# A change to a kernel

A Trainium2 kernel in raw Bass. Each change is traced through the code before it is run; then its result is given, and at the end why.

## The inputs

From the reference program:

~~~python
D_MODEL = 1024
BATCH = 1
SEQ = 512
DEPTH = 1
CHUNK = 64
EPS = 1e-6
NEG = -1e30
SWA_HEADS = 8
SWA_KV_HEADS = 2
SWA_HEAD_DIM = 64
SWA_WINDOW = 128
SWA_WINDOW_CHUNKS = SWA_WINDOW // CHUNK
MLA_HEADS = 8
MLA_Q_RANK = 256
MLA_KV_RANK = 128
MLA_NOPE_DIM = 64
MLA_ROPE_DIM = 32
MLA_V_DIM = 64
MLA_Q_BLOCK = 128
ROPE_THETA = 10000.0
SWA_Q_COLS = SWA_HEADS * SWA_HEAD_DIM
SWA_KV_COLS = SWA_KV_HEADS * SWA_HEAD_DIM
IN_COLS = SWA_Q_COLS + 2 * SWA_KV_COLS + MLA_Q_RANK + MLA_KV_RANK + MLA_ROPE_DIM
D_MIX = SWA_HEADS * SWA_HEAD_DIM + MLA_HEADS * MLA_V_DIM
PEER_HEADS = 8
PEER_N_KEYS = 128
PEER_N_EXPERTS = PEER_N_KEYS * PEER_N_KEYS
PEER_KEY_DIM = 128
PEER_TOPK = 16
PEER_TOKEN_BLOCK = 128
kernel_name = "hybrid_swa_mla_peer_adaln_block"
_drawn_inputs = setup_inputs
def setup_inputs(seed: int = 0) -> dict:
    key = jax.random.key(seed)
    ks = jax.random.split(key, 24)
    f32 = jnp.float32
    L = DEPTH
    def nrm(k, shape, scale):
        return jax.random.normal(k, shape, f32) * scale
    def gain(k, shape):
        return 1.0 + 0.05 * jax.random.normal(k, shape, f32)
    x = jax.random.normal(ks[0], (BATCH, SEQ, D_MODEL), f32)
    c = jax.random.normal(ks[1], (BATCH, D_MODEL), f32)
    positions = (jnp.arange(SEQ, dtype=jnp.int32)[None, :]
                 + jax.random.randint(ks[2], (BATCH, 1), 0, 1024, dtype=jnp.int32))
    return {
        'x': x,
        'c': c,
        'positions': positions,
        'w_ada': nrm(ks[3], (L, D_MODEL, 6 * D_MODEL), 0.5 * D_MODEL ** -0.5),
        'b_ada': nrm(ks[4], (L, 6 * D_MODEL), 0.02),
        'norm1_g': gain(ks[5], (L, D_MODEL)),
        'norm2_g': gain(ks[6], (L, D_MODEL)),
        'w_in': nrm(ks[7], (L, D_MODEL, IN_COLS), D_MODEL ** -0.5),
        'swa_q_norm': gain(ks[8], (L, SWA_HEAD_DIM)),
        'swa_k_norm': gain(ks[9], (L, SWA_HEAD_DIM)),
        'swa_sinks': nrm(ks[10], (L, SWA_HEADS), 1.0),
        'mla_q_a_norm': gain(ks[11], (L, MLA_Q_RANK)),
        'mla_kv_a_norm': gain(ks[12], (L, MLA_KV_RANK)),
        'mla_w_uq': nrm(ks[13], (L, MLA_Q_RANK, MLA_HEADS * (MLA_NOPE_DIM + MLA_ROPE_DIM)), MLA_Q_RANK ** -0.5),
        'mla_w_ukv': nrm(ks[14], (L, MLA_KV_RANK, MLA_HEADS * (MLA_NOPE_DIM + MLA_V_DIM)), MLA_KV_RANK ** -0.5),
        'mla_q_norm': gain(ks[15], (L, MLA_NOPE_DIM + MLA_ROPE_DIM)),
        'mla_k_norm': gain(ks[16], (L, MLA_NOPE_DIM + MLA_ROPE_DIM)),
        'w_out': nrm(ks[17], (L, D_MIX, D_MODEL), D_MIX ** -0.5),
        'peer_w_query': nrm(ks[18], (L, D_MODEL, PEER_HEADS * PEER_KEY_DIM), D_MODEL ** -0.5),
        'peer_sub_keys': nrm(ks[19], (L, PEER_HEADS, 2, PEER_N_KEYS, PEER_KEY_DIM // 2), (PEER_KEY_DIM // 2) ** -0.5),
        'peer_u': nrm(ks[20], (L, PEER_N_EXPERTS, D_MODEL), D_MODEL ** -0.5),
        'peer_v': nrm(ks[21], (L, PEER_N_EXPERTS, D_MODEL), PEER_HEADS ** -0.5),
    }
def setup_inputs(seed=0):
    import zlib
    import numpy as np
    out = dict(_drawn_inputs(seed))
    spreads = {}
    factors = {'norm1_g': 4.591,
     'swa_q_norm': 6.842,
     'swa_k_norm': 7.026,
     'mla_q_a_norm': 8.0,
     'mla_kv_a_norm': 4.289,
     'mla_q_norm': 8.0,
     'mla_k_norm': 8.0,
     'norm2_g': 5.47}
    for name, (base, spread) in spreads.items():
        noise = np.random.default_rng([zlib.crc32(name.encode()), seed]).standard_normal(out[name].shape)
        drawn = base * np.exp(spread * noise) if base else spread * noise
        out[name] = __import__('jax').numpy.asarray(drawn.astype(out[name].dtype))
    for name, factor in factors.items():
        out[name] = (out[name] * factor).astype(out[name].dtype)
    return out
~~~

## The kernel

This version passes the check below. Parts that the changes do not touch are left out, as marked.

~~~python
import concourse.bass as bass
from concourse import mybir
from concourse.alu_op_type import AluOpType as ALU
from contextlib import ExitStack
F32 = mybir.dt.float32
F32R = mybir.dt.float32r
I32 = mybir.dt.int32
U32 = mybir.dt.uint32
ACT = mybir.ActivationFunctionType
X = mybir.AxisListType.X
P = 128
D = 1024
T = 512
KD = D // P
# ... lines 15 to 19 left out
MH, NOPE, ROPE, VD = 8, 64, 32, 64
QK = NOPE + ROPE
# ... lines 22 to 29 left out
PH, NK, KTOP, PD = 8, 128, 16, 64
NT = NK
HB = 4
CH = 512
# ... lines 34 to 37 left out
XR = P // XT
TD = ND * P - XT
SLOTS = PH * KTOP
SU = SLOTS + SLOTS // XR
S0, SEARCH, BUILD, GP, GB = 11, 17, P // (2 * HB), 16, 4
NROWS = 7
# ... lines 44 to 50 left out
def build(nc, xT, c, positions, position_cols, w_ada, b_ada, norm1_g, norm2_g, w_in, swa_q_norm, swa_k_norm,
# ... lines 52 to 54 left out
    with ctx:
        def sem(name):
            return ctx.enter_context(nc.semaphore(name))
        BASE = 16512
        END = 229344
        def region(start, entries):
            out, at = [], start
# ... lines 62 to 69 left out
        (res, ident, ones, iota, cT, b_cols, ada, g1, g2, gs, eps, spent), at0 = region(BASE, [
            ("res", [P, KD, T], F32),
            ("ident", [P, P], F32), ("ones", [P, P], F32), ("iota", [P, P], F32),
            ("cT", [P, KD], F32), ("b_cols", [P, 6 * KD], F32), ("ada", [P, 6 * KD], F32),
            ("g1", [P, KD], F32), ("g2", [P, KD], F32), ("gs", [P, KD], F32), ("eps", [P, 1], F32), ("spent", [P, 3], F32)])
        ring, at1 = region(at0, [(f"ring{i}", [P, KD, CH], F32) for i in range(3)])
        (hT,), at2 = region(at1, [("hT", [P, KD, T], F32)])
        (oT,), _ = region(at1, [("oT", [P, KD, T], F32)])
        (m_late,), _ = region(at0, [("m_late", [P, 2, 2 * MH, QK], F32)])
        (wlo0, whi0, wlo2), _ = region(at0, [("wlo0", [P, KD, CH], F32R), ("whi0", [P, KD, CH], F32R), ("wlo2", [P, KD, CH], F32R)])
        (oTlo,), _ = region(at1, [("oTlo", [P, KD, T], F32R)])
# ... lines 81 to 96 left out
        accs = m2[:].rearrange("p a h d -> p (a h d)")[:, 1024:2048].rearrange("p (a c) -> p a c", a=2)
# ... lines 98 to 111 left out
        (qpT,), _ = region(at1, [("qpT", [P, PH, T], F32)])
        (h2hi, h2lo), at3 = region(at2, [("h2hi", [P, KD, T], F32R), ("h2lo", [P, KD, T], F32R)])
        (y_more,), _ = region(at2, [("y_more", [P, D], F32)])
        (h2T,), at_h = region(at3, [("h2T", [P, KD, T], F32)])
        (skT, rstd2), at_h = region(at_h, [("skT", [P, PH, NK], F32), ("rstd2", [P, T], F32)])
        (whi1,), _ = region(at_h, [("whi1", [P, KD, CH], F32R)])
        (oThi,), _ = region(at2, [("oThi", [P, KD, T], F32R)])
        (sout0, sout1), at_h = region(at_h, [("sout0", [P, 2 * PH, NK], F32), ("sout1", [P, 2 * PH, NK], F32)])
        (sout2,), _ = region(at0, [("sout2", [P, 2 * PH, NK], F32)])
# ... lines 121 to 132 left out
        (wS, E, Ef, E2, wg, aa, cc, spread), at_t = region(at_t, [
            ("wS", [P, P], F32), ("E", [P, SLOTS], U32), ("Ef", [P, SLOTS], F32), ("E2", [P, SU - SLOTS], U32),
            ("wg", [P, SU], F32), ("aa", [P, SU], F32), ("cc", [P, SU], F32), ("spread", [P, XT], F32)])
# ... lines 136 to 142 left out
        row_res, _ = region(BASE, [(f"row_res{b}", [P, D], F32) for b in range(4)])
        x_part = rows[0]
        rows = [t[:] for t in rows + row_res]
        (late,), at_l = region(END - KD * CH * 4, [("late", [P, KD, CH], F32)])
# ... lines 147 to 153 left out
        assert at5 <= at_t - 2 * SLOTS * 4 - 4 * (3 * SU + 2 * XT)
        ps = ctx.enter_context(nc.psum_tensor("ps", [P, 8, 512], F32))
        ada_ps = ps[:, 7, 0:6 * KD]
        abf = ps[:, 1, 0:2 * SLOTS].rearrange("p (a h k) -> p a h k", a=2, h=PH)
        gates = nc.dram_tensor("gates", (ND - 1, P, NT, P), F32).ap()
        gelus = nc.dram_tensor("gelus", (NT, P, TD), F32).ap()
        x1 = nc.dram_tensor("x1", (P, KD, T), F32).ap()
        more = nc.dram_tensor("more", (2, XT, SLOTS), F32).ap()
# ... lines 162 to 166 left out
        chunk_in = [sem(f"chunk_in{i}") for i in range(6)]
# ... lines 168 to 172 left out
        ms1 = sem("ms1")
        eps_ready = sem("eps_ready")
        sd1 = sem("sd1")
        ada_done = sem("ada_done")
        ada_read = sem("ada_read")
# ... lines 178 to 183 stand in the diff
        z_sb = sem("z_sb")
        z_stat = sem("z_stat")
        z_var = sem("z_var")
        z_sd = sem("z_sd")
        zn_ready = sem("zn_ready")
# ... lines 189 to 244 left out
        s_in = sem("s_in")
        s_free = sem("s_free")
        eq_ready = sem("eq_ready")
        x_cols = sem("x_cols")
        x_tok_ready = sem("x_tok_ready")
        e_ready = sem("e_ready")
        x1_out = sem("x1_out")
        x1_in = sem("x1_in")
        more_ready = sem("more_ready")
        more_out = sem("more_out")
        more_in = sem("more_in")
        spread_ready = sem("spread_ready")
        row_in = [sem(f"row_in{b}") for b in range(NROWS)]
        row_used = sem("row_used")
        aa_gelu = sem("aa_gelu")
        cc_ready = sem("cc_ready")
# ... lines 261 to 272 left out
        y_ps = sem("y_ps")
        y_sb = sem("y_sb")
# ... lines 275 to 278 left out
        weights_of = {"ada": w_ada, "in": w_in, "out": w_out, "query": peer_w_query}
        chunks, slot, place, uses = [], [], {}, [0] * 6
        for kind, j, at in (("ada", 2, 0), ("ada", 3, 1), ("ada", 0, 3), ("ada", 1, 4), ("in", 1, 2), ("in", 2, 0), ("in", 0, 1),
                            ("ada", 4, 3), ("ada", 5, 4), ("ada", 8, 3), ("ada", 9, 4), ("out", 0, 2), ("out", 1, 0),
                            ("ada", 6, 5), ("ada", 7, 5), ("query", 0, 2), ("query", 1, 0), ("ada", 10, 5), ("ada", 11, 5)):
            place[kind, j] = len(chunks)
            chunks.append((kind, weights_of[kind], j, min(CH, weights_of[kind].shape[1] - j * CH)))
            slot.append((at, uses[at]))
            uses[at] += 1
        ada_order = [j for kind, _, j, _ in chunks if kind == "ada"]
        direct = [ada_order[1], ada_order[3]]
        prepared = [j for j in ada_order if j not in direct]
        def acc(j):
            return (accs_late if j in (6, 7, 10, 11) else accs)[:, prepared.index(j) % 2, :]
        def ada_at(col):
# ... lines 294 to 299 stand in the diff
        def chunk(n):
            at = slot[n][0]
            return ring[at][:] if at < 3 else spare[at - 3]
        NSMALL = 11
        units = [("s", b, None, g) for b in range(TT) for g in range(SG)] + \
# ... lines 305 to 325 left out
        def z_bank(q):
            return q % 6 if q < 2 * TT else 6
        build_at = {p: S0 + (p - 1) * (SEARCH + BUILD) + SEARCH for p in range(1, TT)}
        search_at = {p: build_at[p] - SEARCH for p in range(1, TT)}
        search_at[0] = 0
# ... lines 331 to 337 stand in the diff
        for p in range(1, TT):
# ... lines 339 to 348 stand in the diff
            return (p - 1) * 2 * BUILD + 2 * i + half
        NGROUPS = 2 * sum(steps_of.values())
        def dense(of, k):
            return of[:, k, 0:TD]
        def gathered(of):
# ... lines 354 to 358 left out
        def _(sp):
            def load_chunk(n):
                at, before = slot[n]
                if before:
                    sp.wait_ge(chunk_used[at], before)
                _, w, j, cols = chunks[n]
                sp.dma_start(chunk(n)[:, :, 0:cols],
                             w[:, j * CH:j * CH + cols].rearrange("(k p) n -> p k n", p=P)).then_inc(chunk_in[at], 16)
            sp.dma_start(cT[:], c).then_inc(c_in, 16)
            sp.dma_start(res[:], xT).then_inc(x_in, 16)
            load_chunk(0)
            load_chunk(1)
            for n in range(2, place["out", 1]):
                load_chunk(n)
            sp.wait_ge(mt_ps, 4 * TT)
            load_chunk(place["out", 1])
            sp.wait_ge(o_sb, NU)
            for n in range(place["ada", 6], place["ada", 10]):
                load_chunk(n)
            sp.wait_ge(mix_ps, KD)
            sp.dma_start(skT[:], sub_keys).then_inc(sk_in, 16)
            def load_tile(m):
                if 3 <= m < NT + 3:
                    sp.wait_ge(u_lo, m - 2)
                elif m >= NT + 3:
                    sp.wait_ge(v_lo, m - NT - 2)
                src = u_tiles[m] if m < NT else v_tiles[m - NT]
                sp.dma_start(raw[m % 3][:], src).then_inc(t_in[m % 3], 16)
# ... lines 387 to 391 left out
            sp.wait_ge(x1_ready, KD)
            sp.dma_start(x1, res[:]).then_inc(x1_out, 16)
            for p in range(1, TT):
                sp.wait_ge(s_copied, p + 1)
                sp.dma_start(keys[p], sout[p][:].rearrange("p a n -> p (a n)")).then_inc(s_out[p % 2], 16)
            def send_gates(p, part):
                sp.wait_ge(g_sb, p * 2 * BUILD + 2)
                part_ = slice(part * (NT // GP), (part + 1) * (NT // GP))
                sp.dma_start(gates[p - 1, :, part_, :], stage[:, part_, :]).then_inc(g_out, 16)
            def load_weights(n):
                if n >= 4:
                    sp.wait_ge(c_mul, n - 3)
                if n % GB == 0:
                    b = n // GB
                    sp.dma_start(gate[b % 2][:], gates[:, :, n:n + GB, :].rearrange("a p i t -> p a i t")).then_inc(gate_in[b % 2], 16)
                sp.wait_ge(a_out[n % 2], 16 * (n // 2 + 2))
                sp.dma_start(act_in[n % 4][:], gelus[n]).then_inc(act_back[n % 4], 16)
            for m in range(3, NT + 2):
                load_tile(m)
                for p in range(1, TT):
                    if m == (6 if p == 1 else build_at[p - 1] + 3):
                        sp.wait_ge(s_free, p)
                        sp.wait_ge(s_out[p % 2], 16 * ((p + 1) // 2))
                        sp.dma_start(s[:].rearrange("p a n -> p (a n)"), keys[p]).then_inc(s_in, 16)
# ... lines 416 to 418 left out
                if m == build_at[TT - 1] + 6:
                    sp.wait_ge(more_ready, 1)
                    sp.dma_start(more[0], Ef[P - XT:P, :]).then_inc(more_out, 16)
                    sp.dma_start(more[1], IJW[P - XT:P, 2, :, :].rearrange("p h k -> p (h k)")).then_inc(more_out, 16)
                if m == build_at[TT - 1] + 8:
                    sp.wait_ge(more_out, 32)
                    sp.dma_start(E2[:].bitcast(F32), more[0].rearrange("t (r k) -> (t r) k", r=XR)).then_inc(more_in, 16)
                    sp.dma_start(wg[:, SLOTS:SU], more[1].rearrange("t (r k) -> (t r) k", r=XR)).then_inc(more_in, 16)
                if m == tail_at + 4:
                    sp.wait_ge(oh_used, NGROUPS + 2)
                    sp.wait_ge(g_out, 16 * GP * (ND - 1))
                    for n in range(4):
                        load_weights(n)
            for n in range(NT):
                if n + 2 < NT:
# ... lines 434 to 443 stand in the diff
        def _(pool):
            nc.gpsimd.memset(eps[:], EPS).then_inc(eps_ready, 1)
            nc.gpsimd.memset(ones[:], 1.0).then_inc(const, 1)
            nc.gpsimd.iota(iota[:], pattern=[[1, P]], base=0, channel_multiplier=0,
                           allow_small_or_imprecise_dtypes=True).then_inc(const, 1)
# ... lines 449 to 452 left out
            def sum_squares(out, squares, ready, done, count):
                for k in range(1, count):
# ... lines 455 to 457 left out
                    nc.gpsimd.tensor_tensor(out, squares[:, 0, :] if k == 1 else out, squares[:, k, :], ALU.add).then_inc(done, 1)
# ... lines 459 to 470 left out
            def gather(g):
                if g == 0:
                    pool.wait_ge(e_ready, 1)
                    pool.wait_ge(x_tok_ready, 1)
                    pool.wait_ge(x1_out, 16)
                if g >= NROWS:
                    pool.wait_ge(row_used, g - NROWS + 1)
# ... lines 478 to 480 left out
                at = E[:, slot_:slot_ + 1] if slot_ < SLOTS else E2[:, slot_ - SLOTS:slot_ - SLOTS + 1]
                nc.gpsimd.indirect_dma_start(rows[g % NROWS], None, table,
                                             bass.IndirectOffsetOnAxis(ap=at, axis=0)).then_inc(row_in[g % NROWS], 16)
# ... lines 484 to 490 left out
            while g < 2 * SU:
# ... lines 492 to 494 left out
        def _(act):
            steps = [0]
            def settled(ins):
                steps[0] += 1
                ins.then_inc(act_step, 1)
                act.wait_ge(act_step, steps[0])
            act.sem_inc(gelu_done, 1)
            act.sem_inc(g_sb, 2)
            for b in range(2):
                act.sem_inc(a_out[b], 16)
# ... lines 505 to 517 left out
            act.wait_ge(x_in, 16)
            for k in range(KD):
                nc.scalar.activation(hT[:, k, :], res[:, k, :], ACT.Square).then_inc(sq1, 1)
            act.wait_ge(const, 1)
            act.wait_ge(ms1, 1)
# ... lines 523 to 529 stand in the diff
                nc.scalar.activation(hT[:, k, :], hT[:, k, :], ACT.Identity, bias=ada[:, k:k + 1]).then_inc(h_ready, 1)
            act.dma_start(wuq[:], mla_w_uq.rearrange("(k p) n -> p k n", p=P)).then_inc(up_in, 16)
            act.dma_start(wukv[:], mla_w_ukv).then_inc(up_in, 16)
            def copy_z(n, tt):
                q = z_order.index(n) * TT + tt
                cols = chunks[place["in", n]][3]
                act.wait_ge(z_ps, q + 1)
                dst, src = z[:, tt, n * CH:n * CH + cols], ps[:, z_bank(q), 0:cols]
# ... lines 538 to 540 left out
                nc.scalar.activation(dst, src, ACT.Copy).then_inc(z_sb, 1)
# ... lines 542 to 562 left out
            for tt in range(TT):
                act.wait_ge(zt_ps, tt + 1)
                nc.scalar.activation(kcT[:, :, tt * P:(tt + 1) * P], ps[:, tt, :].rearrange("p (g t) -> p g t", g=4),
                                     ACT.Copy).then_inc(zt_sb, 1)
            def copy_projections(tt):
# ... lines 568 to 570 left out
                nc.scalar.activation(mq[:, 512:768], ps[:, 1, 0:256], ACT.Copy).then_inc(up_sb, 1)
                act.wait_ge(up_ps, 2 * tt + 2)
                nc.scalar.activation(kvm[:, tt, :], ps[:, 2:4, :].rearrange("p a b -> p (a b)"), ACT.Copy).then_inc(up_sb, 1)
# ... lines 574 to 585 left out
            def copy_queries(tt):
                act.wait_ge(zq_ps, tt + 1)
                nc.scalar.activation(qTs[:, :, tt * P:(tt + 1) * P], ps[:, tt, :].rearrange("p (g t) -> p g t", g=SG),
                                     ACT.Copy).then_inc(zq_sb, 1)
# ... lines 590 to 623 left out
            def exponentials(u):
                kind, b, _, _ = units[u]
# ... lines 626 to 637 left out
            def copy_pt(u):
                kind, b, _, _ = units[u]
# ... lines 640 to 643 left out
                nc.scalar.activation(pt[:, u % 2, slots_, :], ps[:, 4 + u % 2, :].rearrange("p (s q) -> p s q", q=P)[:, slots_, :],
                                     ACT.Copy).then_inc(pt_sb, 1)
            exponentials(0)
            whi, n = parts["out", 0][0], place["out", 0]
            for u in range(NU):
# ... lines 649 to 651 left out
                if u == 16:
                    act.wait_ge(chunk_in[slot[n][0]], 16 * (slot[n][1] + 1))
# ... lines 654 to 660 left out
                if 24 <= u < 24 + KD // 2:
                    nc.scalar.activation(oThi[:, u - 24, :], oT[:, u - 24, :], ACT.Copy).then_inc(o_hi, 1)
            def high_w(key):
                n = place[key]
                act.wait_ge(chunk_in[slot[n][0]], 16 * (slot[n][1] + 1))
                nc.scalar.activation(parts[key][0][:], chunk(n), ACT.Copy).then_inc(w_hi, 1)
            act.wait_ge(o_sb, NU)
            for k in range(KD // 2, KD):
                nc.scalar.activation(oThi[:, k, :], oT[:, k, :], ACT.Copy).then_inc(o_hi, 1)
            high_w(("out", 1))
            nc.scalar.activation(spent[:, 1:2], eps[:], ACT.Sqrt)
            for k in range(KD):
                act.wait_ge(x1_ready, k + 1)
                nc.scalar.activation(h2T[:, k, :], res[:, k, :], ACT.Square).then_inc(sq2, 1)
# ... lines 675 to 685 left out
            for h in range(PH):
                act.wait_ge(qp_ps, h + 1)
                nc.scalar.activation(qpT[:, h, :], ps[:, h % 4, :], ACT.Copy).then_inc(qp_sb, 1)
            def high(m):
# ... lines 690 to 692 left out
                elif m >= NT + 3:
                    act.wait_ge(y_ps, m - NT - 2)
                nc.scalar.activation(hi[m % 3][:], raw[m % 3][:], ACT.Copy).then_inc(t_hi, 1)
# ... lines 696 to 709 left out
            act.sem_inc(gelu_done, 1)
            def gelu(n):
                act.wait_ge(a_ps, n + 1)
                act.wait_ge(a_out[n % 2], 16 * (n // 2 + 1))
                nc.scalar.activation(act_out[n % 2][:], ps[:, DOT_BANKS[n % 2], 0:TD], ACT.Gelu).then_inc(gelu_done, 1)
                act.wait_ge(gelu_done, n + 3)
                act.dma_start(gelus[n], act_out[n % 2][:]).then_inc(a_out[n % 2], 16)
            def weigh_one_hot(p, i, half):
# ... lines 718 to 721 left out
                for t in range(HB):
                    col = (2 * i + half) * HB + t
                    last = nc.scalar.activation(ohW[half][:, t, :], eqI[:, half, t, :], ACT.Copy, scale=wS[:, col:col + 1])
                last.then_inc(ohw_ready, 1)
            def copy_gates(p, i, half):
                q, col = group(p, i, half), (2 * i + half) * HB
                act.wait_ge(oh_used, q + 3)
                nc.scalar.activation(stage[:, :, col:col + HB],
                                     ps[:, 2 + half, :].rearrange("p (t i) -> p i t", t=HB), ACT.Copy).then_inc(g_sb, 1)
# ... lines 731 to 733 left out
            def high_c(n):
                act.wait_ge(c_mul, n + 1)
                if n >= 4:
                    act.wait_ge(y_ps, n - 3)
                nc.scalar.activation(chi[n % 4][:], cf[n % 2][:], ACT.Copy).then_inc(c_hi, 1)
            high(2)
            for n in range(NT):
                if n >= 1:
                    high(n + 2)
                if n in building:
# ... lines 744 to 749 left out
                    if i == 0 and p >= 2:
                        act.wait_ge(g_out, 16 * GP * (p - 1))
                    for half in range(2):
                        copy_gates(p, i, half)
# ... lines 754 to 760 stand in the diff
                for p in range(TT):
                    if n == search_at[p] + (9 if p == 0 else 14):
                        weights(p)
            for n in range(NT):
# ... lines 765 to 769 left out
        def _(pe):
            def arrived(n):
                at, before = slot[n]
                pe.wait_ge(chunk_in[at], 16 * (before + 1))
            def modulation(j):
                order = prepared.index(j)
                pe.wait_ge(acc_done, order + 1)
                for q in range(CH // P):
                    col = j * (CH // P) + q
                    last = nc.tensor.matmul(ada_at(col), acc(j)[:, q * P:(q + 1) * P],
                                            ones[:, 0:1], start=True, stop=True)
                last.then_inc(ada_done, 1)
            def modulation_row(j):
# ... lines 783 to 795 stand in the diff
            pe.sem_inc(oh_used, 2)
            pe.wait_ge(const, 3)
            pe.wait_ge(c_in, 16)
            pe.wait_ge(sq1_sum, KD - 1)
            nc.tensor.matmul(ps[:, 6, :], ones[:], rstd1, start=True, stop=True).then_inc(ms1, 1)
# ... lines 801 to 806 left out
            def z_tile(n, tt):
                at = place["in", n]
                q = z_order.index(n) * TT + tt
                if tt == 0:
                    arrived(at)
# ... lines 812 to 815 left out
                cols = chunks[at][3]
                for k in range(KD):
                    if q == 0:
                        pe.wait_ge(h_ready, k + 1)
                    last = nc.tensor.matmul(ps[:, z_bank(q), 0:cols], hT[:, k, tt * P:(tt + 1) * P],
                                            chunk(at)[:, k, 0:cols], start=(k == 0), stop=(k == KD - 1))
# ... lines 822 to 824 left out
                if tt == TT - 1:
                    pe.wait_ge(z_ps, q + 1)
                    pe.sem_inc(chunk_used[slot[at][0]], 1)
# ... lines 828 to 846 left out
            def project(tt):
                cols = slice(tt * P, (tt + 1) * P)
# ... lines 849 to 898 left out
            def transposes(u):
                kind, b, _, _ = units[u]
# ... lines 901 to 964 left out
            pe.sem_inc(chunk_used[slot[place["out", 0]][0]], 1)
# ... lines 966 to 973 left out
            pe.sem_inc(chunk_used[slot[place["out", 1]][0]], 1)
# ... lines 975 to 977 left out
            nc.tensor.matmul(ps[:, 5, :], ones[:], h2T[:, KD - 1, :], start=False, stop=True).then_inc(ms2, 1)
# ... lines 979 to 982 left out
            pe.sem_inc(chunk_used[slot[place["query", 0]][0]], 1)
# ... lines 984 to 991 left out
            pe.sem_inc(chunk_used[slot[place["query", 1]][0]], 1)
# ... lines 993 to 1009 left out
            def turn_tokens(part, done):
# ... lines 1011 to 1013 left out
                else:
                    pe.wait_ge(row_used, SLOTS)
                for k in range(KD):
                    cols = slice(k * P, (k + 1) * P)
                    last = nc.tensor.transpose(x_tok[:, cols], part[:, cols], ident[:])
                last.then_inc(x_tok_ready, 1)
            def dot(n):
# ... lines 1021 to 1023 left out
                for k in range(KD):
                    cols = slice(k * P, (k + 1) * P)
# ... lines 1026 to 1043 left out
            for n in range(NT):
# ... lines 1045 to 1051 left out
                else:
                    if n == 4:
                        turn_tokens(x_part, 1)
                    if n == tail_at + 1:
                        turn_tokens(y_tok, 2)
                    dot(n)
            def mix(n):
# ... lines 1059 to 1063 left out
                for d in (1, 2, 3, 6, 7, 4, 5, 0) if n == 0 else range(KD):
                    if n == 0 and d == 7:
                        pe.wait_ge(gelu_done, NT + 1)
                    if n == 0 and d == 4:
                        pe.wait_ge(row_used, SU)
                    if n == 0 and d == 0:
                        pe.wait_ge(gelu_done, NT + 2)
                    cols = slice(d * P, (d + 1) * P)
                    out = ps[:, d, 0:TD]
                    nc.tensor.matmul(out, hi[m % 3][:, cols], chi[n % 4][:], start=(n == 0), stop=False)
                    nc.tensor.matmul(out, hi[m % 3][:, cols], clo[n % 4][:], start=False, stop=False)
                    last = nc.tensor.matmul(out, lo[m % 3][:, cols], chi[n % 4][:], start=False, stop=False)
                last.then_inc(y_ps, 1)
            for n in range(NT - 2):
# ... lines 1078 to 1084 stand in the diff
                    m = NT + n
# ... lines 1086 to 1092 stand in the diff
                nc.tensor.matmul(ps[:, d, TD:ND * P], y_more[:, cols], spread[:], start=True, stop=True).then_inc(y_ps, 1)
        @block.vector
        def _(dve):
            steps = [0]
            def settled(ins):
                steps[0] += 1
                ins.then_inc(dve_step, 1)
                dve.wait_ge(dve_step, steps[0])
            tt_ = nc.vector.tensor_tensor
# ... lines 1102 to 1104 left out
            def modulate(j):
                n = place["ada", j]
                order = prepared.index(j)
                at, before = slot[n]
                dve.wait_ge(chunk_in[at], 16 * (before + 1))
                if order >= 2:
                    dve.wait_ge(ada_done, ada_order.index(prepared[order - 2]) + 1)
                sums = acc(j)
                settled(nc.vector.tensor_scalar(sums, chunk(n)[:, 0, :], cT[:, 0:1], None, ALU.mult))
                for k in range(1, KD):
                    settled(nc.vector.scalar_tensor_tensor(out=sums, in0=chunk(n)[:, k, :], scalar=cT[:, k:k + 1],
                                                           in1=sums, op0=ALU.mult, op1=ALU.add))
                dve.sem_inc(chunk_used[at], 1)
                dve.sem_inc(acc_done, 1)
            def modulation(piece, chunks_done):
                dve.wait_ge(ada_done, chunks_done)
                cols = slice(piece * KD, (piece + 1) * KD)
                settled(tt_(ada[:, cols], ps[:, 3, cols] if piece == 0 else ada_ps[:, cols], b_cols[:, cols], ALU.add))
            dve.wait_ge(c_in, 16)
# ... lines 1124 to 1129 stand in the diff
                                                   op0=ALU.add, op1=ALU.mult))
            for k in range(KD):
                nc.vector.scalar_tensor_tensor(out=hT[:, k, :], in0=res[:, k, :], scalar=gs[:, k:k + 1], in1=rstd1,
                                               op0=ALU.mult, op1=ALU.mult).then_inc(h_scaled, 1)
                if k == 5:
                    modulation(0, 4)
                    dve.sem_inc(shift_ready, 1)
# ... lines 1137 to 1139 left out
            tt_(g_mla[0:QK, 0:1], g_mla[0:QK, 0:1], g_mla[0:QK, 1:2], ALU.mult)
            settled(tt_(g_swa[:, 0, :], g_swa[:, 0, :], g_swa[:, SH, :], ALU.mult))
# ... lines 1142 to 1146 left out
            for sc in range(2):
                settled(tt_(ang[:, :, sc, :], posqf[:].unsqueeze(2).to_broadcast([P, TT, ROPE // 2]),
                            freq[:].unsqueeze(1).to_broadcast([P, TT, ROPE // 2]), ALU.mult))
                nc.vector.tensor_scalar(turns[:, :, sc, :], ang[:, :, sc, :], 0.15915494309189535,
                                        0.25 if sc == 0 else 0.0, ALU.mult, ALU.add)
            settled(nc.vector.memset(sm[:], 0.0))
            settled(nc.vector.tensor_scalar(turns, turns, ROUND, None, ALU.add))
            settled(nc.vector.tensor_scalar(turns, turns, ROUND, None, ALU.subtract))
            for part in (PI2_A, PI2_B, PI2_C):
                settled(nc.vector.scalar_tensor_tensor(out=ang.rearrange("p t s f -> p (t s f)"),
                                                       in0=turns.rearrange("p t s f -> p (t s f)"), scalar=-part,
                                                       in1=ang.rearrange("p t s f -> p (t s f)"), op0=ALU.mult, op1=ALU.add))
            settled(nc.vector.tensor_scalar(ang[:, :, 0, :], ang[:, :, 0, :], 1.5707963267948966, None, ALU.add))
# ... lines 1160 to 1178 left out
            nc.vector.tensor_scalar(rz[:, :, SH:10], ss[:, :, SH:10], 1.0 / SD, EPS, ALU.mult, ALU.add).then_inc(z_var, 1)
# ... lines 1180 to 1190 left out
            def sum_queries(tt):
                dve.wait_ge(zq_stat, tt + 1)
                nc.vector.tensor_reduce(ss[:, tt, 0:SH], zsq_q.rearrange("p (h d) -> p h d", d=SD), X, ALU.add).then_inc(zq_summed, 1)
                dve.wait_ge(zq_summed, tt + 1)
                nc.vector.tensor_scalar(rz[:, tt, 0:SH], ss[:, tt, 0:SH], 1.0 / SD, EPS, ALU.mult, ALU.add).then_inc(z_var, 1)
            dve.wait_ge(trig_ready, 1)
            def rope(tt):
# ... lines 1198 to 1201 left out
                x1, x2 = m[:, :, NOPE:NOPE + 16], m[:, :, NOPE + 16:QK]
# ... lines 1203 to 1210 left out
                tt_(x2, t2, t0, ALU.add).then_inc(m_roped, 1)
            def sum_heads(tt):
                dve.wait_ge(m_sq, tt + 1)
                settled(nc.vector.tensor_reduce(mss[:], msq, X, ALU.add))
                nc.vector.tensor_scalar(mrz[:], mss[:], 1.0 / QK, EPS, ALU.mult, ALU.add).then_inc(m_var, 1)
            def norm_heads(tt):
# ... lines 1217 to 1219 left out
                tt_(m, m, mrz[:].unsqueeze(2).to_broadcast([P, 2 * MH, QK]), ALU.mult).then_inc(m_ready, 1)
            def norm_queries(tt):
# ... lines 1222 to 1224 left out
                tt_(zh, zh, rz[:, tt, 0:SH].unsqueeze(2).to_broadcast([P, SH, SD]), ALU.mult).then_inc(zqn_ready, 1)
# ... lines 1226 to 1263 left out
            def scale_probs(u):
                kind, b, _, _ = units[u]
# ... lines 1266 to 1273 left out
            def copy_out(u):
                kind, b, sub, j0 = units[u]
                dve.wait_ge(o_ps, u + 1)
                cols = slice(b * P, (b + 1) * P)
# ... lines 1278 to 1292 left out
            def low_w(key, count):
                dve.wait_ge(w_hi, count)
                whi, wlo = parts[key]
                tt_(wlo[:], chunk(place[key]), whi[:].bitcast(F32), ALU.subtract).then_inc(w_split, 1)
# ... lines 1297 to 1300 left out
            for k in range(KD):
                dve.wait_ge(o_hi, k + 1)
                tt_(oTlo[:, k, :], oT[:, k, :], oThi[:, k, :].bitcast(F32), ALU.subtract).then_inc(o_split, 1)
# ... lines 1304 to 1306 left out
            for m in range(KD):
                dve.wait_ge(mix_ps, m + 1)
                nc.vector.scalar_tensor_tensor(out=res[:, m, :], in0=ps[:, m % 4, :], scalar=ada[:, 2 * KD + m:2 * KD + m + 1],
                                               in1=res[:, m, :], op0=ALU.mult, op1=ALU.add).then_inc(x1_ready, 1)
# ... lines 1311 to 1316 left out
            def low_h2(k):
                dve.wait_ge(h2_hi, k + 1)
                nc.vector.scalar_tensor_tensor(out=h2lo[:, k, :], in0=h2T[:, k, :],
                                               scalar=ada[:, 3 * KD + k:3 * KD + k + 1],
                                               in1=h2hi[:, k, :].bitcast(F32), op0=ALU.add, op1=ALU.subtract).then_inc(h2_split, 1)
# ... lines 1322 to 1331 left out
            dve.sem_inc(ada_read, 1)
# ... lines 1333 to 1353 left out
            def row_dot(g):
                if g == SLOTS:
                    dve.wait_ge(x_tok_ready, 2)
                dve.wait_ge(row_in[g % NROWS], 16 * (g // NROWS + 1))
                row = rows[g % NROWS]
                nc.vector.scalar_tensor_tensor(out=row, in0=row, scalar=1.0, in1=x_tok, op0=ALU.mult, op1=ALU.mult,
                                               accum_out=aa[:, g:g + 1]).then_inc(row_used, 1)
            def search(p, pause):
# ... lines 1362 to 1366 left out
                dve.sem_inc(s_free, 1)
# ... lines 1368 to 1381 left out
                tt_(eW[:], best[:], best[:, :, 0:1].to_broadcast([P, PH, KTOP]), ALU.subtract).then_inc(best_ready, 1)
# ... lines 1383 to 1406 left out
            def one_hot(p, i, half):
                q, col = group(p, i, half), (2 * i + half) * HB
# ... lines 1409 to 1423 left out
            nc.vector.tensor_reduce(spread[:], ident[:].rearrange("p (t r) -> p t r", r=XR), X, ALU.add).then_inc(spread_ready, 1)
# ... lines 1425 to 1448 left out
            def weigh(n):
# ... lines 1450 to 1458 left out
                tt_(c[:, 0:sent].rearrange("p (a t) -> p a t", t=P), a[:, 0:sent].rearrange("p (a t) -> p a t", t=P),
                    gate[b % 2][:, :, r, :], ALU.mult)
                tt_(c[:, sent:TD], a[:, sent:TD], stage[:, n, 0:TD - sent], ALU.mult).then_inc(c_mul, 1)
            def low_c(n):
                dve.wait_ge(c_hi, n + 1)
                tt_(clo[n % 4][:], cf[n % 2][:], chi[n % 4][:].bitcast(F32), ALU.subtract).then_inc(c_lo, 1)
            def low_v(n):
                m = NT + n
                dve.wait_ge(t_hi, m + 1)
                tt_(lo[m % 3][:], raw[m % 3][:], hi[m % 3][:].bitcast(F32), ALU.subtract).then_inc(v_lo, 1)
            def row_sum(n):
                g = SU + n
                dve.wait_ge(row_in[g % NROWS], 16 * (g // NROWS + 1))
                dve.wait_ge(cc_ready, 1)
                if n == SLOTS:
                    dve.wait_ge(a_ps, NT)
                row, y = rows[g % NROWS], y_tok if n < SLOTS else y_more
                if n in (0, SLOTS):
                    nc.vector.tensor_scalar(y[:], row, cc[:, n:n + 1], None, ALU.mult).then_inc(row_used, 1)
                else:
                    dve.wait_ge(row_used, g)
                    nc.vector.scalar_tensor_tensor(out=y[:], in0=row, scalar=cc[:, n:n + 1], in1=y[:],
                                                   op0=ALU.mult, op1=ALU.add).then_inc(row_used, 1)
            dve.wait_ge(oh_used, NGROUPS + 2)
            tt_(y_tok[:].rearrange("p (k t r) -> p k t r", k=KD, r=XR), gathered_more(h2hi).bitcast(F32), gathered_more(h2lo).bitcast(F32), ALU.add)\
                .then_inc(x_cols, 1)
            for g in range(SLOTS, SU):
# ... lines 1486 to 1492 stand in the diff
            weigh(2)
            low_c(1)
            low_v(0)
            low_c(2)
            low_v(1)
            for n in range(NT):
                if n + 3 < NT:
                    weigh(n + 3)
                if n + 2 < NT:
# ... lines 1502 to 1513 stand in the diff
    import numpy as np
    import concourse.bacc as bacc
    from concourse.bass_utils import run_bass_kernel_spmd as run
    a = {n: np.asarray(v) for n, v in inputs.items()}
    def cols(v):
        return np.ascontiguousarray(v.reshape(-1, P).T)
    sent = {
        "xT": np.ascontiguousarray(a["x"][0].T.reshape(KD, P, T).transpose(1, 0, 2)),
        "c": cols(a["c"][0]),
        "positions": np.ascontiguousarray(a["positions"][0]),
        "position_cols": cols(a["positions"][0]),
        "w_ada": a["w_ada"][0], "b_ada": cols(a["b_ada"][0]),
        "norm1_g": cols(a["norm1_g"][0]), "norm2_g": cols(a["norm2_g"][0]),
# ... lines 1527 to 1546 left out
~~~

## The check

Each version is built for the chip and then run in the instruction-level simulator with its race detector on. The run must end, and the outputs must be finite and agree with the reference within bounds. A version can fail by a data race, a semaphore race, a deadlock, NaN or inf, wrong values, a read of memory that it has not written, or a refusal by the build. The simulator fills memory that was never written with NaN and refuses most reads of bytes that still belong to an earlier tile. The race detector takes semaphore waits and drains, with what follows from them, as order. Queue order serves between TensorE's matmuls and transposes, except in the row-tile case below; on another engine it does not order a compute instruction's write after an earlier compute instruction's read, whatever the distance. It also counts as data races, when nothing orders them, two engines on one PSUM bank and 32-partition quadrant, reads included; two matmuls from different row tiles of one tiling mode into one bank and quadrant; and two Pool instructions in which different Q7 cores both read or both write the same 16 partitions, the cores being counted from each operand's start partition. A wait on an engine's compute instruction covers its earlier compute instructions. Most reads of SBUF or PSUM bytes last written under another tensor's name are refused, padding included.

## Change 1, to the kernel above

~~~diff
--- before.py
+++ after.py
@@ -178,6 +178,7 @@
         ada_row = sem("ada_row")
         ada_row_sb = sem("ada_row_sb")
         shift_ready = sem("shift_ready")
+        half_done = sem("half_done")
         h_scaled = sem("h_scaled")
         h_ready = sem("h_ready")
         z_ps = sem("z_ps")
@@ -294,6 +295,8 @@
             return ps[:, 3, col:col + 1] if col < KD else ada_ps[:, col:col + 1]
         def row_ps(j):
             return ps[0:1, 4 + direct.index(j), :]
+        def row_cols(j):
+            return CH if j == direct[0] else CH // 2
         def ada_rows(j):
             at = T * (1 + direct.index(j))
             return pb[:].rearrange("p a j k -> p (a j k)")[0:1, at:at + CH]
@@ -331,7 +334,7 @@
         steps_of = {p: BUILD if p < TT - 1 else BUILD - XT // (2 * HB) for p in range(1, TT)}
         tail_at = build_at[TT - 1] + steps_of[TT - 1]
         building = {build_at[p] + i: (p, i) for p in range(1, TT) for i in range(steps_of[p])}
-        FILL, PAUSES, MORE = {1: 12, 2: 10, 3: 10}, 15, 4
+        FILL, PAUSES, EARLY, LAST = {1: 9, 2: 11, 3: 12}, 15, 4, NT - 4
         def products(i):
             return 3 if i % 5 == 3 else 2
         row_step = []
@@ -339,10 +342,13 @@
             row_step += [search_at[p] + 1 + j * PAUSES // FILL[p] for j in range(FILL[p])]
             row_step += [build_at[p] + i for i in range(steps_of[p]) for _ in range(products(i))]
         assert len(row_step) >= SLOTS
-        sums_at = [n for n in range(NT) for _ in range(2 if n % MORE == MORE - 1 else 1)][:SU]
-        more_at = tail_at + 3 + (SU - SLOTS) // 2
-        row_step = row_step[:SLOTS] + [tail_at + 2 + j // 2 for j in range(SU - SLOTS)] + [NT + n for n in sums_at]
+        sums_at = [j * LAST // (SU - EARLY) for j in range(SU - EARLY)]
+        more_at = tail_at + 2 + (SU - SLOTS) // 2
+        row_step = row_step[:SLOTS] + [tail_at + 2 + j // 2 for j in range(SU - SLOTS)] + \
+            [more_at + 1 + j // 2 for j in range(EARLY)] + [NT + n for n in sums_at]
         assert len(row_step) == 2 * SU
+        D_LAST = tuple(range(KD // 2, KD)) + tuple(range(KD // 2))
+        assert [(2 * SU - j) % NROWS for j in (7, 6)] == [5, 6]
         x_tok = ps[:, 4:6, :].rearrange("p a c -> p (a c)")
         v_rows = v_tiles.rearrange("n p d -> (n p) d")
         def group(p, i, half):
@@ -434,10 +440,13 @@
                     load_tile(NT + n + 2)
                 if n + 4 < NT:
                     load_weights(n + 4)
+            sp.wait_ge(x1_out, 16)
+            sp.wait_ge(row_used, 2 * SU - 5)
+            sp.dma_start(res[:, KD // 2:KD, :], x1[:, KD // 2:KD, :]).then_inc(x1_in, 16)
             sp.wait_ge(row_used, 2 * SU)
-            sp.dma_start(res[:], x1).then_inc(x1_in, 16)
-            for d in range(KD):
-                sp.wait_ge(y_sb, d + 1)
+            sp.dma_start(res[:, 0:KD // 2, :], x1[:, 0:KD // 2, :]).then_inc(x1_in, 16)
+            for i, d in enumerate(D_LAST):
+                sp.wait_ge(y_sb, i + 1)
                 sp.dma_start(outT[d], res[:, d, :]).then_inc(out_done, 16)
             sp.wait_ge(out_done, 16 * KD)
         @block.gpsimd
@@ -523,7 +532,7 @@
             nc.scalar.activation(rstd1, ps[:, 6, :], ACT.Sqrt, bias=eps[:], scale=1.0 / D).then_inc(sd1, 1)
             for j in direct:
                 act.wait_ge(ada_row, direct.index(j) + 1)
-                nc.scalar.activation(ada_rows(j), row_ps(j), ACT.Copy).then_inc(ada_row_sb, 1)
+                nc.scalar.activation(ada_rows(j)[:, 0:row_cols(j)], row_ps(j)[:, 0:row_cols(j)], ACT.Copy).then_inc(ada_row_sb, 1)
             act.wait_ge(shift_ready, 1)
             for k in range(KD):
                 act.wait_ge(h_scaled, k + 1)
@@ -754,7 +763,7 @@
                     continue
                 if n == more_at:
                     act.wait_ge(row_used, SU)
-                    nc.scalar.activation(cc[:], aa[:], ACT.Gelu).then_inc(aa_gelu, 1)
+                    nc.scalar.activation(ps[:, 1, 0:SU], aa[:], ACT.Gelu).then_inc(aa_gelu, 1)
                 if n >= NT - 3:
                     high_c(n - (NT - 3))
                 gelu(n)
@@ -783,13 +792,17 @@
                 n = place["ada", j]
                 arrived(n)
                 for k in range(KD):
-                    last = nc.tensor.matmul(row_ps(j), cT[:, k:k + 1], chunk(n)[:, k, :], start=(k == 0), stop=(k == KD - 1))
+                    last = nc.tensor.matmul(row_ps(j)[:, 0:row_cols(j)], cT[:, k:k + 1], chunk(n)[:, k, 0:row_cols(j)],
+                                            start=(k == 0), stop=(k == KD - 1))
                 last.then_inc(ada_row, 1)
             def modulation_turned(j):
+                if row_cols(j) < CH:
+                    pe.wait_ge(half_done, 1)
+                for q in range(row_cols(j) // P, CH // P):
+                    nc.tensor.matmul(ada_at(j * (CH // P) + q), accs[:, 0, q * P:(q + 1) * P], ones[:, 0:1], start=True, stop=True)
                 pe.wait_ge(ada_row_sb, direct.index(j) + 1)
-                for q in range(CH // P):
-                    col = j * (CH // P) + q
-                    last = nc.tensor.matmul(ada_at(col), ada_rows(j)[:, q * P:(q + 1) * P], ones[0:1, 0:1],
+                for q in range(row_cols(j) // P):
+                    last = nc.tensor.matmul(ada_at(j * (CH // P) + q), ada_rows(j)[:, q * P:(q + 1) * P], ones[0:1, 0:1],
                                             start=True, stop=True)
                 last.then_inc(ada_done, 1)
                 pe.sem_inc(chunk_used[slot[place["ada", j]][0]], 1)
@@ -1078,7 +1091,7 @@
                 mix(n)
             pe.wait_ge(v_lo, NT)
             pe.wait_ge(c_lo, NT)
-            for d in range(KD):
+            for d in D_LAST:
                 cols = slice(d * P, (d + 1) * P)
                 out = ps[:, d, 0:TD]
                 for n in range(NT - 2, NT):
@@ -1086,7 +1099,7 @@
                     nc.tensor.matmul(out, hi[m % 3][:, cols], chi[n % 4][:], start=False, stop=False)
                     nc.tensor.matmul(out, hi[m % 3][:, cols], clo[n % 4][:], start=False, stop=False)
                     nc.tensor.matmul(out, lo[m % 3][:, cols], chi[n % 4][:], start=False, stop=(n == NT - 1))
-                if d == 0:
+                if d == D_LAST[0]:
                     pe.wait_ge(row_used, 2 * SU)
                     pe.wait_ge(spread_ready, 1)
                 nc.tensor.transpose(ps[:, d, ND * P:T], y_tok[:, cols], ident[:])
@@ -1124,6 +1137,19 @@
             modulate(prepared[0])
             reverse(rstd1, sd1)
             modulate(prepared[1])
+            def modulate_half(j):
+                n = place["ada", j]
+                at, before = slot[n]
+                cols = slice(row_cols(j), CH)
+                dve.wait_ge(chunk_in[at], 16 * (before + 1))
+                dve.wait_ge(ada_done, 1)
+                sums = accs[:, 0, cols]
+                settled(nc.vector.tensor_scalar(sums, chunk(n)[:, 0, cols], cT[:, 0:1], None, ALU.mult))
+                for k in range(1, KD):
+                    settled(nc.vector.scalar_tensor_tensor(out=sums, in0=chunk(n)[:, k, cols], scalar=cT[:, k:k + 1],
+                                                           in1=sums, op0=ALU.mult, op1=ALU.add))
+                dve.sem_inc(half_done, 1)
+            modulate_half(direct[1])
             dve.wait_ge(small_in, 16 * NSMALL)
             modulation(1, 2)
             settled(nc.vector.scalar_tensor_tensor(out=gs[:], in0=ada[:, KD:2 * KD], scalar=1.0, in1=g1[:],
@@ -1486,7 +1512,9 @@
                 row_dot(g)
             dve.wait_ge(aa_gelu, 1)
             dve.wait_ge(more_in, 32)
-            tt_(cc[:], cc[:], wg[:], ALU.mult).then_inc(cc_ready, 1)
+            tt_(cc[:], ps[:, 1, 0:SU], wg[:], ALU.mult).then_inc(cc_ready, 1)
+            for n in range(EARLY):
+                row_sum(n)
             weigh(0)
             weigh(1)
             low_c(0)
@@ -1502,12 +1530,13 @@
                     low_v(n + 2)
                 for j, at in enumerate(sums_at):
                     if at == n:
-                        row_sum(j)
+                        row_sum(EARLY + j)
                 if n + 3 < NT:
                     low_c(n + 3)
-            dve.wait_ge(x1_in, 16)
-            for d in range(KD):
-                dve.wait_ge(y_ps, NT - 2 + d + 1)
+            for i, d in enumerate(D_LAST):
+                if i % (KD // 2) == 0:
+                    dve.wait_ge(x1_in, 16 * (1 + i // (KD // 2)))
+                dve.wait_ge(y_ps, NT - 2 + i + 1)
                 nc.vector.scalar_tensor_tensor(out=res[:, d, :], in0=ps[:, d, :], scalar=ada[:, 5 * KD + d:5 * KD + d + 1],
                                                in1=res[:, d, :], op0=ALU.mult, op1=ALU.add).then_inc(y_sb, 1)
 def kernel(**inputs):
~~~

### Trace

**1. The diff, hunk by hunk.**
- A semaphore `half_done`.
- `row_cols(j)`: 512 for `direct[0]`, 256 for the other.
- `FILL`, `EARLY = 4`, `LAST = NT - 4`, `sums_at`, `more_at` and `row_step` change; `D_LAST` and an assert on `NROWS` are new.
- SP: the single `x1` reload becomes two DMAs, `res[:, 4:8]` and `res[:, 0:4]`, both on `x1_in`. Output stores follow `D_LAST`.
- ACT: `ada_rows` copies are narrowed, and the gelu of `aa` goes to `ps[:, 1, 0:SU]` instead of `cc`.
- PE: row matmuls are narrowed, half of the columns come from `accs[:, 0, ...]`, and the final loop runs in `D_LAST` order.
- DVE: `modulate_half`; `cc` is computed from PSUM; four early `row_sum` calls; final loop in `D_LAST` order with staged `x1_in` waits.

**2. Sizes.** `XT` is in an omitted line, but 128 slots give `SU = 128 + XT`. The assert needs 2·SU ≡ 5 mod 7. Among powers of two below 128 that leaves XT = 4 or 32. Since `steps_of` subtracts `XT // (2 * HB)`, and the transfers start at partition `P - XT`, 32 is the likely value. Then SU = 160 and 2·SU = 320. With TT = 4, `build_at[3]` = 94, `tail_at` = 106 and `more_at` = 124, inside the 128-step loop. The row products number 9+11+12 = 32, plus 35+35+26 = 96, which is 128, so `len(row_step) >= SLOTS` holds. The total is 128+32+4+156 = 320, and the second assert holds.

**3. Does `modulate_half` damage an accumulator?** `ada_order` begins 2, 3, 0, 1, 4, so `direct` = [3, 1] and `prepared` = [2, 0, 4, ...]. The half for j = 1 writes `accs[:, 0, 256:512]`, which chunk 2 used. `dve.wait_ge(ada_done, 1)` places it after the matmuls that read chunk 2's sums. The next writer of `accs[:, 0]` is `modulate(4)`, whose own wait is only `ada_done` 1. However, the printed DVE sequence runs `modulate_half`, then the `hT` loop containing `modulation(0, 4)`, which waits for `ada_done` 4, the increment that follows PE's read of the half. The calls of `modulate` for later chunks are not printed; the printed stretch up to that wait contains none.

**4. PE's side of the half.** `modulation_turned(1)` waits `half_done` 1 and runs columns 6 and 7 from the sums, then waits `ada_row_sb` 2 and runs columns 4 and 5 from `ada_rows`. All four columns of bank 3 are written. `ada_rows(1)[:, 0:256]` is all that ACT writes and all that PE reads. For j = 3 `range(4, 4)` is empty. The later `chunk_used` increment follows PE's wait on `half_done`, so DVE's reads of the chunk precede its reload. `settled` finishes each DVE step before the next.

**5. Does the gelu in bank 1 collide?** ACT waits `row_used` SU, then writes. DVE reads after `aa_gelu`. The first `mix` writes bank 1 with d = 1 and needs `chi[0]` and `clo[0]`, which DVE makes with `low_c(0)`, after the `cc` product. The lines with `mix`'s waits are left out, but the operand itself requires that order. The DVE product has one PSUM input and one SBUF input; float32 into PSUM from ACT is legal. The gelu covers all SU columns that are read, so nothing unwritten is consumed.

**6. Early sums.** `row_sum(0)` overwrites `y_tok`, which PE transposed for `turn_tokens(y_tok, 2)`. `dve.wait_ge(x_tok_ready, 2)` in `row_dot(SLOTS)` is earlier on DVE. `cc_ready` is waited on, and gather SU + 3 waits `row_used` SU - 3, already reached by the row dots. No cycle is visible. The loop sums are numbers 4 to 159; the last has `sums_at` = 155·124 // 156 = 123. Sum 128 is j = 124 at step 98, and it starts `y_more`.

**7. Are the reloaded halves of `res` free?** Four `row_res` tiles of 4 KiB cover `res`, as rows 3 to 6 of 7. `res[:, 4:8]` is rows 5 and 6. Their last users are g = 313 and 314, and `row_used` 315 covers both. Rows 3 and 4 are last used by 318 and 319, covered by 320. `x1_out` is waited on first. The memory side is ordered.

**8. Does each `x1_in` wait name one DMA?** SP issues:

`sp.dma_start(res[:, KD // 2:KD, :], x1[:, KD // 2:KD, :]).then_inc(x1_in, 16)`
`sp.wait_ge(row_used, 2 * SU)`
`sp.dma_start(res[:, 0:KD // 2, :], x1[:, 0:KD // 2, :]).then_inc(x1_in, 16)`

Nothing between the two waits for the first DMA to finish. `row_used` 320 comes from DVE's sums, which do not depend on `x1_in`: DVE's first wait on it comes after all sums. So both 1 MiB loads can be in flight together.

DVE's first wait is `dve.wait_ge(x1_in, 16 * (1 + i // (KD // 2)))` with i = 0, that is, 16. It is meant for the first load. The second load's increments can supply all or part of the 16. The Trainium skill's DMA page states that completion is not FIFO per issuing engine, and that two DMAs in flight sharing a semaphore let a wait pass before the earlier one has landed. Being both on SP's queue therefore closes nothing.

Could another wait order them? DVE waits `y_ps` NT - 1, which comes from PE after `row_used` 2·SU; PE does not wait on `x1_in`. SP's next wait, `y_sb` 1, is after both issues. No line orders them.

**9. Consequence and comparison.** The old code had one DMA and a wait of 16, which only that DMA could satisfy. The other shared counters printed wait for the total (`more_out` 32, `more_in` 32, `out_done` 16·KD) or serialise each issue behind consumption. If the wait passes on the second load's counts, the read of `res[:, 4, :]` is also unordered with the first load. That data race follows from the ambiguous wait, so the wait itself is the earlier fault.

**10. Final loops.** PE, DVE and SP all use `D_LAST`, so `y_ps` NT - 2 + i + 1 and `y_sb` i + 1 name the right bank. The first bank, 4, carries the `row_used` 2·SU and `spread_ready` waits before reading `y_tok`. These are consistent.

**11. Weighing.** The half modulation, the bank 1 gelu, the early sums and the reordering all close. The fault that stands is the wait on `x1_in` 16, which two unordered DMA increments can meet. This is a property of the ordering rather than of timing, so the detector is expected to report a semaphore race; a data race on `res` would be its consequence. Values could well come out right in the simulator if the first load lands first.

Verdict before the run: it fails with a semaphore race (chance of passing: 7 in 100).

### Result

The version failed with a semaphore race.

~~~text
SemaphoreRace: DVE (I-18815) waits for semaphore $201 x1_in >= 16, which can be met by SP (I-1227) (incremented it to 16) and also by SP (I-1229) (incremented it to 32): on hardware the wait may pass after either.
~~~

## Trying a fix

Step 8 already found this fault. SP's I-1227 and I-1229 are the two reloads of `res`, taking x1_in ($201) to 16 and 32, and DVE's I-18815 is its wait for 16. SP has to see the first reload's 16 before issuing the second, which also needs no further semaphore.

~~~diff
--- before.py
+++ after.py
@@ -445,4 +445,5 @@
             sp.dma_start(res[:, KD // 2:KD, :], x1[:, KD // 2:KD, :]).then_inc(x1_in, 16)
             sp.wait_ge(row_used, 2 * SU)
+            sp.wait_ge(x1_in, 16)
             sp.dma_start(res[:, 0:KD // 2, :], x1[:, 0:KD // 2, :]).then_inc(x1_in, 16)
             for i, d in enumerate(D_LAST):
~~~

The second reload's increments now follow the 16 that DVE's first wait counts, so only the first reload can meet it; the wait for 32 needs both. No deadlock arises: the first reload depends on `x1_out` 16 and `row_used` 315, neither of which needs `x1_in`. The split loads and the `D_LAST` order remain. The remaining risk is a second fault in the bank 1 gelu, the half modulation or left-out lines, which seems small. Chance of passing: 87 in 100.

The patched version passed the check.

The pass confirms the shared counter as the fault, and the patch cures it, but with more order than needed: the loads fill disjoint halves of `res`, and they no longer overlap. "SP has to see the first reload's 16" overstates it: a semaphore for each load, with DVE waiting for 16 on each, would also serve. The early load and the `D_LAST` order stay. The patched version was not run on a chip.

## Why change 1 failed

The rule comes from the message and the Trainium skill's DMA page: completion is not FIFO per issuing engine, and a wait meant for one of two DMAs in flight on one semaphore can pass on the other's counts. Before the change one DMA and one wait for 16 protected these lines.

A chip can be harmed. Both loads span 128 partitions, hence 16 SDMA engines, and mixed completions can sum to 16 before the first half has landed. DVE could then add stale gathered row data in `res[:, 4, :]`; that page reports stale reads of this kind on trn2. This kernel on a chip: not run.

The trace in hindsight. Step 8 decided it, and it holds. Recounting `ada_order`, the 128 products, 320 row steps, `more_at` 124, rows 3 to 6, `row_used` 315 and the last sum's step 123 bears out the printed arithmetic. Two details need care. Step 5 reads as if DVE's `low_c(0)` made `chi[0]` as well as `clo[0]`; ACT makes `chi[0]` in `high_c`, after `c_mul`, which DVE's `weigh(0)` raises after the `cc` product, so the order holds. Step 9's survey passes over `s_out[1]`, on which SP issues the stores for p = 1 and p = 3 before its printed wait of 16.

Step 2 took XT = 32 as likely from an omitted line, step 3 noted unprinted `modulate` calls, and step 5 did without `mix`'s unprinted waits. The patched version keeps those parts, so the simulator accepts them; that shows nothing about the chip. Step 9's data race on `res` was called a consequence: with the patch, DVE's wait for 16 covers the first load, and its wait for 32 covers both.

To carry over. When two DMAs share a semaphore, as when one DMA is split into two, and no earlier wait already shows both complete, check that any wait below the total comes where the second DMA cannot yet have been issued, or that the second is issued only after a wait for the first one's full count, or that each DMA has its own semaphore; issue on one queue does not order their completions.
